# A change to a kernel

A Trainium2 kernel in Tile. Each change is traced through the code before it is run; then its result is given, and at the end why.

## The reference

~~~python
import math
import jax, jax.numpy as jnp
from jax import lax
import numpy as np
D_MODEL = 2048
BATCH = 1
SEQ = 256
DEPTH = 1
CHUNK = 64
Q_BLOCK = 128
EPS = 1e-6
ROPE_THETA = 10000.0
RET_HEADS = 8
RET_QK_DIM = 128
RET_V_DIM = 256
RET_QK_W = RET_HEADS * RET_QK_DIM
RET_V_W = RET_HEADS * RET_V_DIM
MLA_HEADS = 16
Q_LORA = 512
KV_LORA = 512
QK_NOPE = 128
QK_ROPE = 64
V_HEAD = 128
MLA_QK_DIM = QK_NOPE + QK_ROPE
MLA_V_W = MLA_HEADS * V_HEAD
D_FF = 4 * D_MODEL
IN_SPLITS = (RET_QK_W, RET_QK_W, RET_V_W, RET_V_W, Q_LORA, KV_LORA, QK_ROPE, D_MODEL, D_MODEL)
N_IN = sum(IN_SPLITS)
kernel_name = "hybrid_retention_mla_gated_encoder"
def _rmsnorm(x, g):
    x32 = x.astype(jnp.float32)
    y = x32 * lax.rsqrt(jnp.mean(x32 * x32, axis=-1, keepdims=True) + EPS)
    return (y * g.astype(jnp.float32)).astype(x.dtype)
def _rope(t, positions):
    half = t.shape[-1] // 2
    inv = ROPE_THETA ** (-jnp.arange(half, dtype=jnp.float32) / half)
    ang = positions.astype(jnp.float32)[..., None] * inv
    cos = jnp.cos(ang)[:, :, None, :]
    sin = jnp.sin(ang)[:, :, None, :]
    t32 = t.astype(jnp.float32)
    t1, t2 = t32[..., :half], t32[..., half:]
    out = jnp.concatenate([t1 * cos - t2 * sin, t2 * cos + t1 * sin], axis=-1)
    return out.astype(t.dtype)
def _retention(q, k, v):
    B, S, H, dk = q.shape
    dv = v.shape[-1]
    nc = S // CHUNK
    log_gamma = jnp.log(1.0 - 2.0 ** (-5.0 - jnp.arange(H, dtype=jnp.float32)))
    def to_chunks(t):
        return t.reshape(B, nc, CHUNK, H, t.shape[-1]).transpose(1, 0, 3, 2, 4)
    pos = jnp.arange(CHUNK, dtype=jnp.float32)
    lg = log_gamma[:, None]
    intra = jnp.exp(lg[..., None] * jnp.abs(pos[:, None] - pos[None, :]))
    q_dec = jnp.exp(lg * (pos + 1.0))
    k_dec = jnp.exp(lg * (CHUNK - 1.0 - pos))
    c_dec = jnp.exp(log_gamma * CHUNK)
    def step(state, inp):
        qi, ki, vi = inp
        s = jnp.einsum('bhnd,bhmd->bhnm', qi, ki) * intra
        o = (jnp.einsum('bhnm,bhme->bhne', s, vi)
             + jnp.einsum('bhnd,bhde->bhne', qi * q_dec[..., None], state))
        state = state * c_dec[:, None, None] + jnp.einsum(
            'bhmd,bhme->bhde', ki * k_dec[..., None], vi)
        return state, o
    state0 = jnp.zeros((B, H, dk, dv), jnp.float32)
    _, o = lax.scan(step, state0, (to_chunks(q), to_chunks(k), to_chunks(v)))
    return o.transpose(1, 0, 3, 2, 4).reshape(B, S, H, dv)
def _block_causal_attention(q, k, v, scale):
    B, S, H, dqk = q.shape
    nb = S // Q_BLOCK
    qb = q.reshape(B, nb, Q_BLOCK, H, dqk).transpose(1, 0, 2, 3, 4)
    key_chunk = jnp.arange(S) // CHUNK
    def one(args):
        qi, bi = args
        q_chunk = (bi * Q_BLOCK + jnp.arange(Q_BLOCK)) // CHUNK
        mask = key_chunk[None, :] <= q_chunk[:, None]
        s = jnp.einsum('bqhd,bkhd->bhqk', qi, k,
                       preferred_element_type=jnp.float32) * scale
        s = jnp.where(mask, s, -jnp.inf)
        p = jax.nn.softmax(s, axis=-1).astype(v.dtype)
        return jnp.einsum('bhqk,bkhe->bqhe', p, v)
    o = lax.map(one, (qb, jnp.arange(nb)))
    return o.transpose(1, 0, 2, 3, 4).reshape(B, S, H, v.shape[-1])
def _mixer(u, positions, w_in, ret_norm_g, w_ret_o, q_a_norm_g, w_q_b,
           kv_a_norm_g, w_kv_b, w_mla_o, w_out):
    B, S, _ = u.shape
    proj = u @ w_in
    offs = []
    acc = 0
    for w in IN_SPLITS[:-1]:
        acc += w
        offs.append(acc)
    (r_q, r_k, r_v, r_g, c_q, c_kv, k_pe, g_ret, g_mla) = jnp.split(proj, offs, axis=-1)
    rq = _rope(r_q.reshape(B, S, RET_HEADS, RET_QK_DIM), positions).astype(jnp.float32)
    rk = _rope(r_k.reshape(B, S, RET_HEADS, RET_QK_DIM), positions).astype(jnp.float32)
    rk = rk * (RET_QK_DIM ** -0.5)
    rv = r_v.reshape(B, S, RET_HEADS, RET_V_DIM).astype(jnp.float32)
    ry = _retention(rq, rk, rv)
    mu = jnp.mean(ry, axis=-1, keepdims=True)
    var = jnp.mean(jnp.square(ry - mu), axis=-1, keepdims=True)
    ry = ((ry - mu) * lax.rsqrt(var + EPS)).reshape(B, S, RET_V_W) * ret_norm_g.astype(jnp.float32)
    ry = ry.astype(u.dtype) * jax.nn.silu(r_g)
    y_ret = ry @ w_ret_o
    q = (_rmsnorm(c_q, q_a_norm_g) @ w_q_b).reshape(B, S, MLA_HEADS, MLA_QK_DIM)
    q_nope, q_pe = q[..., :QK_NOPE], _rope(q[..., QK_NOPE:], positions)
    kv = (_rmsnorm(c_kv, kv_a_norm_g) @ w_kv_b).reshape(B, S, MLA_HEADS, QK_NOPE + V_HEAD)
    k_nope, v = kv[..., :QK_NOPE], kv[..., QK_NOPE:]
    k_pe = _rope(k_pe.reshape(B, S, 1, QK_ROPE), positions)
    qf = jnp.concatenate([q_nope, q_pe], axis=-1)
    kf = jnp.concatenate([k_nope, jnp.broadcast_to(k_pe, (B, S, MLA_HEADS, QK_ROPE))], axis=-1)
    my = _block_causal_attention(qf, kf, v, MLA_QK_DIM ** -0.5)
    y_mla = my.reshape(B, S, MLA_V_W) @ w_mla_o
    merged = jax.nn.sigmoid(g_ret) * y_ret + jax.nn.sigmoid(g_mla) * y_mla
    return merged @ w_out
def setup_inputs(seed: int = 0) -> dict:
    key = jax.random.key(seed)
    ks = jax.random.split(key, 20)
    f32 = jnp.float32
    def nrm(k, shape, fan_in):
        return jax.random.normal(k, shape, f32) * (fan_in ** -0.5)
    def gain(k, shape):
        return 1.0 + 0.02 * jax.random.normal(k, shape, f32)
    x = jax.random.normal(ks[0], (BATCH, SEQ, D_MODEL), f32)
    start = jax.random.randint(ks[1], (BATCH, 1), 0, 4096, dtype=jnp.int32)
    positions = (start + jnp.arange(SEQ, dtype=jnp.int32)[None, :]).astype(jnp.int32)
    return {
        "x": x,
        "positions": positions,
        "norm_mix_g": gain(ks[2], (DEPTH, D_MODEL)),
        "w_in": nrm(ks[3], (DEPTH, D_MODEL, N_IN), D_MODEL),
        "ret_norm_g": gain(ks[4], (DEPTH, RET_V_W)),
        "w_ret_o": nrm(ks[5], (DEPTH, RET_V_W, D_MODEL), RET_V_W),
        "q_a_norm_g": gain(ks[6], (DEPTH, Q_LORA)),
        "w_q_b": nrm(ks[7], (DEPTH, Q_LORA, MLA_HEADS * MLA_QK_DIM), Q_LORA),
        "kv_a_norm_g": gain(ks[8], (DEPTH, KV_LORA)),
        "w_kv_b": nrm(ks[9], (DEPTH, KV_LORA, MLA_HEADS * (QK_NOPE + V_HEAD)), KV_LORA),
        "w_mla_o": nrm(ks[10], (DEPTH, MLA_V_W, D_MODEL), MLA_V_W),
        "w_out": nrm(ks[11], (DEPTH, D_MODEL, D_MODEL), D_MODEL),
        "norm_mlp_g": gain(ks[12], (DEPTH, D_MODEL)),
        "w_up": nrm(ks[13], (DEPTH, D_MODEL, D_FF), D_MODEL),
        "w_down": nrm(ks[14], (DEPTH, D_FF, D_MODEL), D_FF),
        "norm_f_g": gain(ks[15], (D_MODEL,)),
    }
def reference(x, positions, norm_mix_g, w_in, ret_norm_g, w_ret_o, q_a_norm_g, w_q_b,
              kv_a_norm_g, w_kv_b, w_mla_o, w_out, norm_mlp_g, w_up, w_down, norm_f_g):
    h = x
    for l in range(DEPTH):
        u = _rmsnorm(h, norm_mix_g[l])
        h = h + _mixer(u, positions, w_in[l], ret_norm_g[l], w_ret_o[l], q_a_norm_g[l],
                       w_q_b[l], kv_a_norm_g[l], w_kv_b[l], w_mla_o[l], w_out[l])
        z = _rmsnorm(h, norm_mlp_g[l]) @ w_up[l]
        h = h + jnp.square(jax.nn.relu(z)) @ w_down[l]
    return _rmsnorm(h, norm_f_g)
_drawn_inputs = setup_inputs
def setup_inputs(seed=0):
    import zlib
    import numpy as np
    out = dict(_drawn_inputs(seed))
    spreads = {}
    factors = {'norm_mix_g': 3.887,
     'ret_norm_g': 22.912,
     'q_a_norm_g': 24.533,
     'kv_a_norm_g': 26.908,
     'norm_mlp_g': 12.366,
     'norm_f_g': 20.905}
    for name, (base, spread) in spreads.items():
        noise = np.random.default_rng([zlib.crc32(name.encode()), seed]).standard_normal(out[name].shape)
        drawn = base * np.exp(spread * noise) if base else spread * noise
        out[name] = __import__('jax').numpy.asarray(drawn.astype(out[name].dtype))
    for name, factor in factors.items():
        out[name] = (out[name] * factor).astype(out[name].dtype)
    return out
~~~

## The kernel

This version passes the check below. Parts that the changes do not touch are left out, as marked.

~~~python
import math
from contextlib import ExitStack
import numpy as np
import concourse.bass as bass
import concourse.bacc as bacc
import concourse.tile as tile
from concourse import mybir
from concourse._compat import with_exitstack
from concourse.bass_utils import run_bass_kernel_spmd
F32 = mybir.dt.float32
F32R = mybir.dt.float32r
I32 = mybir.dt.int32
AF = mybir.ActivationFunctionType
ALU = mybir.AluOpType
P = 128
S = 256
D = 2048
KT = D // P
LORA = 512
LT = LORA // P
RH = 8
MH = 16
# ... lines 23 to 29 left out
INV_2PI = float(np.float32(1.0 / (2.0 * math.pi)))
C1 = 6.28125
C2 = float(np.float32(2.0 * math.pi - C1))
C3 = float(np.float32(2.0 * math.pi - C1 - C2))
V_MIX, V_RET, V_QA, V_KV, V_MLP = 0, 16, 32, 36, 40
N_VEC = 56
# ... lines 36 to 51 left out
def _decay():
    lg = np.log(1.0 - 2.0 ** (-5.0 - np.arange(RH)))[None, :, None, None]
# ... lines 54 to 61 left out
    return np.ascontiguousarray(d.reshape(P, RH, 256).astype(np.float32))
@with_exitstack
def block_kernel(ctx: ExitStack, tc: tile.TileContext, A):
    nc = tc.nc
    V, SC, G, PE = nc.vector, nc.scalar, nc.gpsimd, nc.tensor
    act = ctx.enter_context(tc.tile_pool(name="act", bufs=6))
    wp = ctx.enter_context(tc.tile_pool(name="wp", bufs=3))
    cp = ctx.enter_context(tc.tile_pool(name="cp", bufs=1))
    sm = ctx.enter_context(tc.tile_pool(name="sm", bufs=2))
    pmm = ctx.enter_context(tc.tile_pool(name="pmm", bufs=4, space=bass.MemoryType.PSUM))
    pat = ctx.enter_context(tc.tile_pool(name="pat", bufs=4, space=bass.MemoryType.PSUM))
    def big(name, dt=F32, shape=(P, KT, S)):
        return act.tile(list(shape), dt, tag="act16", name=name)
    class Pair:
        def __init__(self, name):
            self.t = [big(f"{name}{i}", F32R, (P, KT // 2, 2, S)) for i in range(2)]
        def both(self, k):
            return self.t[k // 8][:, k % 8].rearrange("p j n -> p (j n)")
        def hi(self, k, sl=slice(None)):
            return self.t[k // 8][:, k % 8, 0, sl]
        def lo(self, k, sl=slice(None)):
            return self.t[k // 8][:, k % 8, 1, sl]
        def span(self, k, n):
            b = self.t[k // 8][:, k % 8 : k % 8 + n]
            return b[:, :, 0], b[:, :, 1]
    class Lora:
        def __init__(self, t):
            self.t = t
        def both(self, k):
            return self.t[:, k].rearrange("p j n -> p (j n)")
        def hi(self, k, sl=slice(None)):
            return self.t[:, k, 0, sl]
        def lo(self, k, sl=slice(None)):
            return self.t[:, k, 1, sl]
    def mmps(name):
        return pmm.tile([P, 512], F32, tag="mm", name=name)
    def atps(name):
        return pat.tile([P, 512], F32, tag="at", name=name)
    uid = [0]
    def weights(src, shape):
        uid[0] += 1
        u = uid[0]
        raw = wp.tile(shape, F32, tag="raw", name=f"wr{u}")
        nc.sync.dma_start(raw, src)
        hi = wp.tile(shape, F32R, tag="hi", name=f"wh{u}")
        SC.copy(hi, raw)
        lo = wp.tile(shape, F32R, tag="lo", name=f"wl{u}")
        V.tensor_tensor(out=lo, in0=raw, in1=hi.bitcast(F32), op=ALU.subtract)
        return hi, lo
    def t_pass1(out, w, x, ks, start):
        for k in ks:
            PE.matmul(out, w[0][:, k], x.both(k), start=start and k == ks[0], stop=False)
    def t_pass2(out, w, x, ks, stop):
        for k in ks:
            PE.matmul(out[:, :S], w[1][:, k], x.hi(k), start=False, stop=stop and k == ks[-1])
    def t_tile(out, w, x, nk=KT):
        t_pass1(out, w, x, range(nk), True)
        t_pass2(out, w, x, range(nk), True)
    def t_unit(out, src, x):
        t_tile(out, weights(src, [P, KT, P]), x)
    def n_tile(out, w, x, t, k0, nk, start, stop):
        ts = slice(t * P, (t + 1) * P)
        for k in range(nk):
            PE.matmul(out, x.hi(k0 + k, ts), w[0][:, k], start=start and k == 0, stop=False)
            PE.matmul(out, x.lo(k0 + k, ts), w[0][:, k], start=False, stop=False)
        for k in range(nk):
            PE.matmul(out, x.hi(k0 + k, ts), w[1][:, k], start=False, stop=stop and k == nk - 1)
    def join(out, ps):
        t = sm.tile([P, S], F32, tag="join", bufs=2, name="join")
        SC.copy(t, ps[:, S:])
        V.tensor_tensor(out=out, in0=ps[:, :S], in1=t, op=ALU.add)
    def joined(ps):
        t = sm.tile([P, S], F32, tag="val", bufs=2, name="val")
        join(t, ps)
        return t
    def split(hi, lo, val, scale=None):
        if scale is None:
            SC.copy(hi, val)
            V.tensor_tensor(out=lo, in0=val, in1=hi.bitcast(F32), op=ALU.subtract)
        else:
            SC.activation(hi, val, AF.Copy, scale=scale)
# ... lines 143 to 152 stand in the diff
    for j in range(2):
        raw = wp.tile([P, KT, P], F32, tag="raw", name=f"fr{j}")
# ... lines 155 to 162 stand in the diff
        for k in range(k0, k1):
            split(x.hi(k), x.lo(k), xT[:, k], scale=vec[:, V_MIX + k : V_MIX + k + 1])
        for raw, hi, lo, ps in first:
            split(hi[:, ks], lo[:, ks], raw[:, ks])
# ... lines 167 to 211 stand in the diff
    for j in range(2):
        inv = con[:, C_INV + j : C_INV + j + 1]
        sgn = con[:, C_INV + 2 + j : C_INV + 3 + j]
        ang = ip.tile([P, S], F32, tag="ang", bufs=2, name=f"ang{j}")
        V.tensor_scalar(ang, posf, inv, None, op0=ALU.mult)
        kk = ip.tile([P, S], F32, tag="kk", bufs=2, name=f"kk{j}")
        V.tensor_scalar(kk, ang, INV_2PI, MAGIC, op0=ALU.mult, op1=ALU.add)
        V.tensor_scalar(kk, kk, MAGIC, None, op0=ALU.subtract)
        for cc in (C1, C2, C3):
            V.scalar_tensor_tensor(ang, in0=kk, scalar=-cc, in1=ang, op0=ALU.mult, op1=ALU.add)
        own = ip if j == 0 else cp
        cos = own.tile([P, S], F32, name=f"cos{j}")
        sin = own.tile([P, S], F32, name=f"sin{j}")
        V.scalar_tensor_tensor(kk, in0=ang, scalar=-1.0, in1=ang, op0=ALU.mult, op1=ALU.max)
        SC.activation(sin, ang, AF.Sin, scale=sgn)
        SC.activation(cos, kk, AF.Sin, scale=-1.0, bias=halfpi)
        cosx = cp.tile([P, S], F32, name=f"cosx{j}")
        sinx = cp.tile([P, S], F32, name=f"sinx{j}")
        V.tensor_tensor(out=cosx, in0=cos, in1=rxb, op=ALU.mult)
        V.tensor_tensor(out=sinx, in0=sin, in1=rxb, op=ALU.mult)
        tabs.append((cos, sin, cosx, sinx))
# ... lines 233 to 239 stand in the diff
                out=tmp[d : d + step], in0=ps[s : s + step], in1=sin[s : s + step], op=ALU.mult
            )
        V.tensor_tensor(out=out, in0=ps, in1=cos, op=ALU.mult)
        V.tensor_tensor(out=out, in0=out, in1=tmp, op=ALU.add)
# ... lines 244 to 251 stand in the diff
            rope(qk[:, j, h], ps, tabs[0][2], tabs[0][3], 64)
    rv = big("rv", shape=(P, 2, D))
    for c in range(4):
        pss = [mmps(f"rv{c}{t}") for t in range(2)]
        for kq in range(4):
            w = weights(A["w_rv"][4 * c + kq], [P, 4, 512])
            for t in range(2):
                n_tile(pss[t], w, x, t, 4 * kq, 4, kq == 0, kq == 3)
# ... lines 260 to 276 stand in the diff
            PE.matmul(pS[:, S:384], k[:, P:], q[:, P:], start=True, stop=True)
# ... lines 278 to 283 stand in the diff
            PE.matmul(pO[:, S:], sd[:, P:S], v0, start=True, stop=False)
            PE.matmul(pO[:, S:], sd[:, S:], v1, start=False, stop=True)
            on = rp.tile([P, 2, S], F32, tag="on", bufs=2, name=f"on{h}")
            mv = rp.tile([P, 2, 2], F32, tag="mv", bufs=2, name=f"mv{h}")
            rs = rp.tile([P, 2], F32, tag="rs", bufs=2, name=f"rsd{h}")
            for t in range(2):
                st = rp.tile([P, 6], F32, tag="st", bufs=2, name=f"st{h}{t}")
# ... lines 291 to 297 stand in the diff
                    pO[:, t * S : (t + 1) * S],
                    mv[:, t, 0:1],
                    rs[:, t : t + 1],
# ... lines 301 to 306 stand in the diff
                    o = j * S + t * P
                    PE.transpose(pT[:, o : o + P], on[:, t, j * P : (j + 1) * P], ident)
            for j in range(2):
                e = 2 * h + j
                V.scalar_tensor_tensor(
                    sg[:, j],
                    in0=pT[:, j * S : (j + 1) * S],
                    scalar=vec[:, V_RET + e : V_RET + e + 1],
                    in1=sg[:, j],
                    op0=ALU.mult,
# ... lines 317 to 422 stand in the diff
                for i in range(4):
# ... lines 424 to 451 stand in the diff
    for c in range(4):
        cs = slice(c * 512, (c + 1) * 512)
        pss = [mmps(f"wo{c}{t}") for t in range(2)]
        for kq in range(4):
# ... lines 456 to 488 stand in the diff
        (hi, lo), (dh, dl) = w, hs
        PE.matmul(pd[t][c], dh[:, ts], hi[:, cs], start=i == 0, stop=False)
        PE.matmul(pd[t][c], dh[:, ts], lo[:, cs], start=False, stop=False)
        PE.matmul(pd[t][c], dl[:, ts], hi[:, cs], start=False, stop=i == FT - 1)
    tail = []
    for i in range(FT):
        w = weights(A["w_down"][i], [P, D])
        dh = hp.tile([P, S], F32R, tag="dh", bufs=3, name=f"dh{i}")
        dl = hp.tile([P, S], F32R, tag="dl", bufs=3, name=f"dl{i}")
        split(dh, dl, hid[i // KT][:, i % KT])
        if i < FT - LAST:
            for t in range(2):
                for c in range(4):
                    down(i, t, c, w, (dh, dl))
        else:
            tail.append((i, w, (dh, dl)))
    gf = big("gf", shape=(P, D))
    nc.sync.dma_start(gf, A["norm_f_g"].partition_broadcast(P))
    for t in range(2):
        for c in range(4):
            cs = slice(c * 512, (c + 1) * 512)
            for i, w, hs in tail:
                down(i, t, c, w, hs)
            V.scalar_tensor_tensor(
                hn[:, t, cs], in0=pd[t][c], scalar=rh2[:, t : t + 1], in1=hn[:, t, cs],
                op0=ALU.mult, op1=ALU.add,
            )
            SC.activation(pd[t][c], hn[:, t, cs], AF.Square, accum_out=ssf[:, t, c : c + 1])
            V.tensor_tensor(out=hn[:, t, cs], in0=hn[:, t, cs], in1=gf[:, cs], op=ALU.mult)
        V.reduce_sum(rf[:, t : t + 1], ssf[:, t], axis=mybir.AxisListType.X)
        rms(rf[:, t : t + 1], rf[:, t : t + 1], D, 1)
        for c in range(4):
            cs = slice(c * 512, (c + 1) * 512)
            r = rf[:, t : t + 1]
            if c % 2 == 0:
                V.tensor_scalar(hn[:, t, cs], hn[:, t, cs], r, None, op0=ALU.mult)
            else:
                SC.activation(hn[:, t, cs], hn[:, t, cs], AF.Copy, scale=r)
            nc.sync.dma_start(A["out"][t * P : (t + 1) * P, cs], hn[:, t, cs])
def _t_units(w):
    k, n = w.shape
    return np.ascontiguousarray(w.reshape(k // P, P, n // P, P).transpose(2, 1, 0, 3))
def _n_units(w):
    k, n = w.shape
    u = w.reshape(k // 512, 4, P, n // 512, 512).transpose(3, 0, 2, 1, 4)
    return np.ascontiguousarray(u.reshape(-1, P, 4, 512))
def _cols(v):
    return np.asarray(v).reshape(-1, P).T
def kernel(x, positions, norm_mix_g, w_in, ret_norm_g, w_ret_o, q_a_norm_g, w_q_b,
           kv_a_norm_g, w_kv_b, w_mla_o, w_out, norm_mlp_g, w_up, w_down, norm_f_g):
    x2 = np.ascontiguousarray(np.asarray(x).reshape(S, D))
    w_in = np.asarray(w_in)[0]
    offs = np.cumsum([1024, 1024, 2048, 2048, 512, 512, 64, 2048])
    s_rq, s_rk, s_rv, s_rg, s_cq, s_ckv, s_kpe, s_gret, s_gmla = np.split(w_in, offs, axis=1)
    qb = np.asarray(w_q_b)[0].reshape(LORA, MH, 192)
    kvb = np.asarray(w_kv_b)[0].reshape(LORA, MH, 256)
    def four(w):
        u = _t_units(np.ascontiguousarray(w).reshape(LORA, -1))
        return np.ascontiguousarray(u.reshape(-1, 4, P, LT, P).transpose(0, 2, 1, 3, 4))
    rqk = np.stack([_t_units(s_rq), _t_units(s_rk)], axis=1).reshape(16, P, KT, P)
    ins = {
        "x": x2,
        "xt": np.ascontiguousarray(x2.reshape(S, KT, P).transpose(2, 1, 0)),
        "positions": np.ascontiguousarray(np.asarray(positions).reshape(S)),
        "vec": np.ascontiguousarray(
            np.concatenate(
                [_cols(v) for v in (norm_mix_g, ret_norm_g, q_a_norm_g, kv_a_norm_g, norm_mlp_g)], axis=1
            )
        ),
        "con": _consts(),
        "dec": _decay(),
        "w_rqk": rqk,
        "w_rv": _n_units(s_rv),
        "w_rg": _t_units(s_rg),
        "w_gret": _t_units(s_gret),
        "w_ret_o": _t_units(np.asarray(w_ret_o)[0]),
        "w_cq": _t_units(s_cq),
        "w_ckv": _t_units(s_ckv),
        "w_kpe": _t_units(np.concatenate([s_kpe, s_kpe], axis=1))[0],
        "w_gmla": _t_units(s_gmla),
        "w_qpe": four(qb[:, :, 128:]),
        "w_qn": four(qb[:, :, :128]),
        "w_kn": four(kvb[:, :, :128]),
        "w_v": _n_units(np.ascontiguousarray(kvb[:, :, 128:]).reshape(LORA, D)),
        "w_mla_o": _t_units(np.asarray(w_mla_o)[0]),
        "w_out": _n_units(np.asarray(w_out)[0]),
        "w_up": _t_units(np.asarray(w_up)[0]),
        "w_down": np.ascontiguousarray(np.asarray(w_down)[0].reshape(FT, P, D)),
        "norm_f_g": np.ascontiguousarray(np.asarray(norm_f_g).reshape(D)),
    }
    nc = bacc.Bacc("TRN2", target_bir_lowering=False, num_devices=1)
    A = {
        n: nc.dram_tensor(n, a.shape, mybir.dt.from_np(a.dtype), kind="ExternalInput").ap()
        for n, a in ins.items()
    }
    A["out"] = nc.dram_tensor("out", (S, D), F32, kind="ExternalOutput").ap()
    with tile.TileContext(nc) as tc:
        block_kernel(tc, A)
    res = run_bass_kernel_spmd(nc, [ins], core_ids=[0])
    return np.asarray(res.results[0]["out"]).reshape(1, S, D)
~~~

## The check

Each version is built for the chip and then run in the instruction-level simulator with its race detector on. The run must end, and the outputs must be finite and agree with the reference within bounds. A version can fail by a data race, a semaphore race, a deadlock, NaN or inf, wrong values, a read of memory that it has not written, or a refusal by the build. The simulator fills memory that was never written with NaN and refuses most reads of bytes that still belong to an earlier tile. Tile gives a tile its slot at its first write; tiles of one tag take their slots in the order in which the code first writes them, while other ready work may be reordered; a deadlock over slots is found when the kernel is built. The race detector takes semaphore waits and drains, with what follows from them, as order. Queue order serves between TensorE's matmuls and transposes, except in the row-tile case below; on another engine it does not order a compute instruction's write after an earlier compute instruction's read, whatever the distance. It also counts as data races, when nothing orders them, two engines on one PSUM bank and 32-partition quadrant, reads included; two matmuls from different row tiles of one tiling mode into one bank and quadrant; and two Pool instructions in which different Q7 cores both read or both write the same 16 partitions, the cores being counted from each operand's start partition. A wait on an engine's compute instruction covers its earlier compute instructions. Most reads of SBUF or PSUM bytes last written under another tensor's name are refused, padding included.

## Change 1, to the kernel above

~~~diff
--- before.py
+++ after.py
@@ -143,10 +143,19 @@
             V.scalar_tensor_tensor(
                 lo, in0=val, scalar=scale, in1=hi.bitcast(F32), op0=ALU.mult, op1=ALU.subtract
             )
-    vec = cp.tile([P, N_VEC], F32, name="vec")
-    nc.sync.dma_start(vec, A["vec"])
+    ones = cp.tile([P, P], F32, name="ones")
+    G.memset(ones, 1.0)
+    negh = cp.tile([P, 2], F32, name="negh")
+    G.memset(negh, -0.5)
+    halfpi = cp.tile([P, 1], F32, name="halfpi")
+    G.memset(halfpi, math.pi / 2.0)
+    warm = cp.tile([P, 1], F32, name="warm")
+    SC.activation(warm, halfpi, AF.Copy)
+    rctx = ExitStack()
+    rope_pool = rctx.enter_context(tc.tile_pool(name="rope", bufs=2))
     ictx = ExitStack()
     ip = ictx.enter_context(tc.tile_pool(name="ip", bufs=1))
+    vec = cp.tile([P, N_VEC], F32, name="vec")
     xT = big("xT")
     x = Pair("x")
     first = []
@@ -155,8 +164,10 @@
         hi = wp.tile([P, KT, P], F32R, tag="hi", name=f"fh{j}")
         lo = wp.tile([P, KT, P], F32R, tag="lo", name=f"fl{j}")
         first.append((raw, hi, lo, mmps(f"first{j}")))
-    for k0, k1 in ((0, 2), (2, 4), (4, 8), (8, 12), (12, 16)):
+    for k0, k1 in ((0, 1), (1, 2), (2, 4), (4, 8), (8, 12), (12, 16)):
         ks = slice(k0, k1)
+        if k0 == 0:
+            nc.sync.dma_start(vec, A["vec"])
         nc.sync.dma_start(xT[:, ks], A["xt"][:, ks])
         for j, (raw, hi, lo, ps) in enumerate(first):
             nc.sync.dma_start(raw[:, ks], A["w_rqk"][j, :, ks])
@@ -167,45 +178,41 @@
         for raw, hi, lo, ps in first:
             t_pass1(ps, (hi, lo), x, range(k0, k1), k0 == 0)
             t_pass2(ps, (hi, lo), x, range(k0, k1), k1 == KT)
-    ones = cp.tile([P, P], F32, name="ones")
-    G.memset(ones, 1.0)
-    negh = cp.tile([P, 2], F32, name="negh")
-    G.memset(negh, -0.5)
-    halfpi = cp.tile([P, 1], F32, name="halfpi")
-    G.memset(halfpi, math.pi / 2.0)
+    for q in range(4):
+        c = xT[:, 4 * q : 4 * q + 4]
+        G.tensor_tensor(out=c, in0=c, in1=c, op=ALU.mult)
+    qk1 = [mmps("qk10"), mmps("qk11")]
+    t_unit(qk1[0], A["w_rqk"][2], x)
+    for n in (8, 4, 2, 1):
+        V.tensor_tensor(out=xT[:, :n], in0=xT[:, :n], in1=xT[:, n : 2 * n], op=ALU.add)
     con = cp.tile([P, N_CONST], F32, name="con")
     nc.sync.dma_start(con, A["con"])
     posi = ip.tile([P, S], I32, name="posi")
     nc.sync.dma_start(posi, A["positions"].partition_broadcast(P))
     ident = con[:, C_ID : C_ID + P]
     mask = con[:, C_MASK : C_MASK + 384]
-    for q in range(4):
-        c = xT[:, 4 * q : 4 * q + 4]
-        G.tensor_tensor(out=c, in0=c, in1=c, op=ALU.mult)
-    for n in (8, 4, 2, 1):
-        G.tensor_tensor(out=xT[:, :n], in0=xT[:, :n], in1=xT[:, n : 2 * n], op=ALU.add)
     def rms(out, ss, n, width):
         V.tensor_scalar(out, ss, 1.0 / n, EPS, op0=ALU.mult, op1=ALU.add)
         G.tensor_tensor(out=out, in0=out, in1=negh[:, :width], op=ALU.pow)
     def token_rms(sq, n, name):
         pc = atps(f"{name}c")
         for t in range(2):
-            for k, q in enumerate(sq):
-                PE.matmul(
-                    pc[:, t : t + 1], q[:, t * P : (t + 1) * P], ones[:, :1],
-                    start=k == 0, stop=k == len(sq) - 1,
-                )
+            PE.matmul(pc[:, t : t + 1], sq[:, t * P : (t + 1) * P], ones[:, :1], start=True, stop=True)
         r = cp.tile([P, 2], F32, name=f"{name}r")
         rms(r, pc[:, :2], n, 2)
+        rr = rope_pool.tile([P, 2, P], F32, tag="rr", name=f"{name}d")
+        for t in range(2):
+            V.tensor_scalar(rr[:, t], ones, r[:, t : t + 1], None, op0=ALU.mult)
+        return r, rr
+    def token_spread(rr, name):
         pb = atps(f"{name}b")
         for t in range(2):
-            rr = sm.tile([P, P], F32, tag="rr", bufs=1, name=f"{name}{t}")
-            V.tensor_scalar(rr, ones, r[:, t : t + 1], None, op0=ALU.mult)
-            PE.matmul(pb[:, t * P : (t + 1) * P], rr, ident, start=True, stop=True)
-        return r, pb
-    rx, pb = token_rms([xT[:, 0]], D, "rx")
+            PE.matmul(pb[:, t * P : (t + 1) * P], rr[:, t], ident, start=True, stop=True)
+        return pb
+    rx, rr = token_rms(xT[:, 0], D, "rx")
+    t_unit(qk1[1], A["w_rqk"][3], x)
     rxb = cp.tile([P, S], F32, name="rxb")
-    V.tensor_copy(rxb, pb[:, :S])
+    V.tensor_copy(rxb, token_spread(rr, "rx")[:, :S])
     posf = ip.tile([P, S], F32, name="posf")
     V.tensor_copy(posf, posi)
     tabs = []
@@ -233,7 +240,7 @@
     ictx.close()
     def rope(out, ps, cos, sin, step):
         ps = joined(ps)
-        tmp = sm.tile([P, S], F32, tag="rope", bufs=2, name="rope")
+        tmp = rope_pool.tile([P, S], F32, tag="rope", name="rope")
         for d in range(0, P, step):
             s = d + step if (d // step) % 2 == 0 else d - step
             V.tensor_tensor(
@@ -244,8 +251,8 @@
     qk = big("qk", shape=(P, 2, RH, S))
     for h in range(RH):
         for j in range(2):
-            if h == 0:
-                ps = first[j][3]
+            if h < 2:
+                ps = (first[j][3], qk1[j])[h]
             else:
                 ps = mmps(f"qk{h}{j}")
                 t_unit(ps, A["w_rqk"][2 * h + j], x)
@@ -260,17 +267,29 @@
         for t in range(2):
             SC.activation(rv[:, t, c * 512 : (c + 1) * 512], pss[t], AF.Copy, scale=rx[:, t : t + 1])
     ry = Pair("ry")
+    def gate(out, ps):
+        join(out, ps)
+        V.tensor_tensor(out=out, in0=out, in1=rxb, op=ALU.mult)
+        SC.activation(out, out, AF.Sigmoid)
+    def gate_unit(i):
+        pg = mmps(f"gr{i}")
+        t_unit(pg, A["w_gret"][i], x)
+        gate(m1[:, i], pg)
     with tc.tile_pool(name="rp", bufs=1) as rp:
         dec = rp.tile([P, RH, 256], F32, name="dec")
         nc.sync.dma_start(dec, A["dec"])
-        for h in range(RH):
-            sg = rp.tile([P, 2, S], F32, tag="sg", bufs=2, name=f"sg{h}")
-            for j in range(2):
-                pg = mmps(f"rg{h}{j}")
-                t_unit(pg, A["w_rg"][2 * h + j], x)
-                join(sg[:, j], pg)
-                V.tensor_tensor(out=sg[:, j], in0=sg[:, j], in1=rxb, op=ALU.mult)
-            SC.activation(sg, sg, AF.Silu)
+        sgs, sds, ons = {}, {}, {}
+        def ret_gate(u):
+            h, j = divmod(u, 2)
+            if j == 0:
+                sgs[h] = rp.tile([P, 2, S], F32, tag="sg", bufs=2, name=f"sg{h}")
+            pg = mmps(f"rg{u}")
+            t_unit(pg, A["w_rg"][u], x)
+            o = sgs[h][:, j]
+            join(o, pg)
+            V.tensor_tensor(out=o, in0=o, in1=rxb, op=ALU.mult)
+            SC.activation(o, o, AF.Silu)
+        def ret_scores(h):
             q, k = qk[:, 0, h], qk[:, 1, h]
             pS = atps(f"rs{h}")
             PE.matmul(pS[:, :S], k[:, :P], q, start=True, stop=True)
@@ -278,6 +297,9 @@
             sd = rp.tile([P, 384], F32, tag="sd", bufs=2, name=f"sd{h}")
             V.tensor_tensor(out=sd[:, :S], in0=pS[:, :S], in1=dec[:, h], op=ALU.mult)
             V.tensor_tensor(out=sd[:, S:], in0=pS[:, S:384], in1=dec[:, h, :P], op=ALU.mult)
+            sds[h] = sd
+        def ret_values(h):
+            sd = sds.pop(h)
             pO = atps(f"ro{h}")
             v0, v1 = (rv[:, t, h * S : (h + 1) * S] for t in range(2))
             PE.matmul(pO[:, :S], sd[:, :P], v0, start=True, stop=True)
@@ -291,7 +313,7 @@
                 V.bn_stats(st, pO[:, t * S : (t + 1) * S])
                 V.bn_aggr(mv[:, t], st)
             V.tensor_scalar(rs, mv[:, :, 1], EPS, None, op0=ALU.add)
-            G.tensor_tensor(out=rs, in0=rs, in1=negh[:, :2], op=ALU.pow)
+            G.tensor_tensor(out=rs, in0=rs, in1=negh, op=ALU.pow)
             for t in range(2):
                 V.tensor_scalar(
                     on[:, t],
@@ -301,6 +323,9 @@
                     op0=ALU.subtract,
                     op1=ALU.mult,
                 )
+            ons[h] = on
+        def ret_out(h):
+            on, sg = ons.pop(h), sgs.pop(h)
             pT = atps(f"rt{h}")
             for j in range(2):
                 for t in range(2):
@@ -317,106 +342,131 @@
                     op1=ALU.mult,
                 )
             split(*ry.span(2 * h, 2), sg)
-    def gate(out, ps):
-        join(out, ps)
-        V.tensor_tensor(out=out, in0=out, in1=rxb, op=ALU.mult)
-        SC.activation(out, out, AF.Sigmoid)
-    m1 = big("m1")
+        for h in range(RH):
+            ret_gate(2 * h)
+            ret_scores(h)
+            if h:
+                ret_out(h - 1)
+            ret_gate(2 * h + 1)
+            ret_values(h)
+        m1 = big("m1")
+        gate_unit(0)
+        ret_out(RH - 1)
     for i in range(KT):
-        pg, py = mmps(f"gr{i}"), mmps(f"yr{i}")
-        t_unit(pg, A["w_gret"][i], x)
-        gate(m1[:, i], pg)
+        if i:
+            gate_unit(i)
+        py = mmps(f"yr{i}")
         t_unit(py, A["w_ret_o"][i], ry)
         V.tensor_tensor(out=m1[:, i], in0=joined(py), in1=m1[:, i], op=ALU.mult)
     with ExitStack() as mctx:
         cc = big("cc", F32R, shape=(P, 2 * LT, 2, S))
         kpe = cp.tile([P, S], F32, name="kpe")
-        with tc.tile_pool(name="lp", bufs=1) as lp:
-            for s, (w, g) in enumerate((("w_cq", V_QA), ("w_ckv", V_KV))):
-                ct = lp.tile([P, LT, S], F32, tag="ct", bufs=2, name=f"ct{s}")
-                sq = lp.tile([P, LT, S], F32, tag="sq", bufs=1, name=f"sq{s}")
-                for i in range(LT):
-                    pc = mmps(f"c{s}{i}")
-                    t_unit(pc, A[w][i], x)
-                    join(ct[:, i], pc)
-                    V.tensor_tensor(out=ct[:, i], in0=ct[:, i], in1=rxb, op=ALU.mult)
-                    SC.activation(sq[:, i], ct[:, i], AF.Square)
-                _, pb = token_rms([sq[:, k] for k in range(LT)], LORA, f"c{s}")
-                for k in range(LT):
-                    V.tensor_tensor(out=ct[:, k], in0=ct[:, k], in1=pb[:, :S], op=ALU.mult)
-                    o = cc[:, LT * s + k]
-                    split(o[:, 0], o[:, 1], ct[:, k], scale=vec[:, g + k : g + k + 1])
-            pk = mmps("pk")
-            t_unit(pk, A["w_kpe"], x)
-            rope(kpe, pk, tabs[1][2], tabs[1][3], 32)
-        mp = mctx.enter_context(tc.tile_pool(name="mp", bufs=1))
+        lp = ExitStack()
+        lpool = lp.enter_context(tc.tile_pool(name="lp", bufs=1))
+        cts, rrs = [], []
+        def lora_unit(s):
+            ct = lpool.tile([P, LT, S], F32, name=f"ct{s}")
+            sq = lpool.tile([P, LT, S], F32, tag="sq", name=f"sq{s}")
+            for i in range(LT):
+                pc = mmps(f"c{s}{i}")
+                t_unit(pc, A[("w_cq", "w_ckv")[s]][i], x)
+                join(ct[:, i], pc)
+                V.tensor_tensor(out=ct[:, i], in0=ct[:, i], in1=rxb, op=ALU.mult)
+                SC.activation(sq[:, i], ct[:, i], AF.Square)
+            for n in (2, 1):
+                V.tensor_tensor(out=sq[:, :n], in0=sq[:, :n], in1=sq[:, n : 2 * n], op=ALU.add)
+            cts.append((ct, sq))
+        def lora_norm(s):
+            rrs.append(token_rms(cts[s][1][:, 0], LORA, f"c{s}")[1])
+        def lora_split(s):
+            ct = cts[s][0]
+            pb = token_spread(rrs[s], f"c{s}")
+            for k in range(LT):
+                g = (V_QA, V_KV)[s] + k
+                V.tensor_tensor(out=ct[:, k], in0=ct[:, k], in1=pb[:, :S], op=ALU.mult)
+                o = cc[:, LT * s + k]
+                split(o[:, 0], o[:, 1], ct[:, k], scale=vec[:, g : g + 1])
+        lora_unit(0)
+        pk = mmps("pk")
+        t_unit(pk, A["w_kpe"], x)
+        rope(kpe, pk, tabs[1][2], tabs[1][3], 32)
+        lora_norm(0)
+        lora_unit(1)
+        lora_split(0)
         gm = big("gm")
         for i in range(KT):
             pg = mmps(f"gm{i}")
             t_unit(pg, A["w_gmla"][i], x)
             gate(gm[:, i], pg)
+            if i == 0:
+                lora_norm(1)
+            if i == 1:
+                lora_split(1)
+                lp.close()
+                mp = mctx.enter_context(tc.tile_pool(name="mp", bufs=1))
         my = Pair("my")
-        heads = [None] * MH
-        qpes = [None] * 2
-        pend = []
-        def stage1(h):
+        heads, probs, outs = {}, {}, {}
+        def mla_scores(h):
             qn, kn, v, i = heads[h]
-            qpe = qpes[h // 8][:, (h % 8) // 2]
+            qpe = set0[:, 3, (h // 2) % 4]
             b = slice(64 * (h % 2), 64 * (h % 2) + 64)
             pS = atps(f"ms{h}")
             PE.matmul(pS[:, :P], qn[:, i, :P], kn[:, i, :P], start=True, stop=False)
             PE.matmul(pS[:, :P], qpe[b, :P], kpe[b, :P], start=False, stop=True)
             PE.matmul(pS[:, P:384], qn[:, i, P:], kn[:, i], start=True, stop=False)
             PE.matmul(pS[:, P:384], qpe[b, P:], kpe[b], start=False, stop=True)
-            pr = mp.tile([P, 384], F32, tag="pr", bufs=2, name=f"pr{h}")
+            pr = mp.tile([P, 384], F32, tag="pr", bufs=3, name=f"pr{h}")
             mx = mp.tile([P, 4], F32, tag="mx", bufs=4, name=f"mx{h}")
-            for j, sl in enumerate((slice(0, P), slice(P, 384))):
-                V.tensor_tensor(out=pr[:, sl], in0=pS[:, sl], in1=mask[:, sl], op=ALU.add)
+            parts = (slice(0, P), slice(P, 384))
+            V.tensor_tensor(out=pr, in0=pS[:, :384], in1=mask, op=ALU.add)
+            for j, sl in enumerate(parts):
                 V.reduce_max(mx[:, j : j + 1], pr[:, sl], axis=mybir.AxisListType.X)
             V.tensor_scalar(mx[:, :2], mx[:, :2], -QK_SCALE, None, op0=ALU.mult)
-            for j, sl in enumerate((slice(0, P), slice(P, 384))):
+            for j, sl in enumerate(parts):
                 SC.activation(
                     pr[:, sl], pr[:, sl], AF.Exp, scale=QK_SCALE, bias=mx[:, j : j + 1],
                     accum_out=mx[:, 2 + j : 3 + j],
                 )
             V.reciprocal(mx[:, 2:], mx[:, 2:])
-            for j, sl in enumerate((slice(0, P), slice(P, 384))):
+            for j, sl in enumerate(parts):
                 V.tensor_scalar(pr[:, sl], pr[:, sl], mx[:, 2 + j : 3 + j], None, op0=ALU.mult)
-            return pr
-        def stage2(h, pr, pm):
-            qn, kn, v, i = heads[h]
+            probs[h] = pr
+        def mla_turn(h):
+            pr = probs[h]
             pT = atps(f"mt{h}")
             for b in range(3):
                 PE.transpose(pT[:, b * P : (b + 1) * P], pr[:, b * P : (b + 1) * P], ident)
             pt = mp.tile([P, 384], F32, tag="pt", bufs=2, name=f"pt{h}")
             SC.copy(pt, pT[:, :384])
+            probs[h] = pt
+        def mla_values(h):
+            qn, kn, v, i = heads[h]
+            pt = probs.pop(h)
+            if h % 2 == 0:
+                outs[h // 2] = atps(f"my{h}")
+            pm = outs[h // 2]
             o = (h % 2) * S
             es = slice(i * P, (i + 1) * P)
             PE.matmul(pm[:, o : o + P], v[:, 0, es], pt[:, :P], start=True, stop=True)
             PE.matmul(pm[:, o + P : o + S], v[:, 0, es], pt[:, P:S], start=True, stop=False)
             PE.matmul(pm[:, o + P : o + S], v[:, 1, es], pt[:, S:], start=False, stop=True)
-        def flush(pend):
-            pm = None
-            for h, pr in pend:
-                if h % 2 == 0:
-                    pm = atps(f"my{h}")
-                stage2(h, pr, pm)
-                if h % 2 == 1:
-                    pv = pm.rearrange("p (j n) -> p j n", j=2)
-                    split(*my.span(h - 1, 2), pv)
+            if h % 2 == 1:
+                pv = outs.pop(h // 2).rearrange("p (j n) -> p j n", j=2)
+                split(*my.span(h - 1, 2), pv)
         cq, ckv = Lora(cc[:, :LT]), Lora(cc[:, LT:])
         set0 = big("set0", shape=(P, 4, 4, S))
         set1 = mp.tile([P, 3, 4, S], F32, name="set1")
-        for g in range(4):
+        mg = Pair("mg")
+        mo = {}
+        def mla_projections(g):
             cur = (set0, set1)[g % 2]
-            if g % 2 == 0:
-                qpe = set0[:, 3]
-                w = weights(A["w_qpe"][g // 2], [P, 4, LT, P])
-                for i in range(4):
-                    ps = mmps(f"qp{g}{i}")
-                    t_tile(ps, (w[0][:, i], w[1][:, i]), cq, LT)
-                    rope(qpe[:, i], ps, tabs[1][0], tabs[1][1], 32)
-                qpes[g // 2] = qpe
+            j0 = 2 * (g % 2)
+            w = weights(A["w_qpe"][g // 2, :, j0 : j0 + 2], [P, 2, LT, P])
+            for i in range(2):
+                ps = mmps(f"qp{g}{i}")
+                t_tile(ps, (w[0][:, i], w[1][:, i]), cq, LT)
+                rope(set0[:, 3, j0 + i], ps, tabs[1][0], tabs[1][1], 32)
+                yield
             qn, kn = cur[:, 0], cur[:, 1]
             for dst, src, xx in ((qn, "w_qn", cq), (kn, "w_kn", ckv)):
                 w = weights(A[src][g], [P, 4, LT, P])
@@ -424,28 +474,66 @@
                     ps = mmps(f"{src}{g}{i}")
                     t_tile(ps, (w[0][:, i], w[1][:, i]), xx, LT)
                     join(dst[:, i], ps)
+                    yield
             v = cur[:, 2].rearrange("p (t a) n -> p t (a n)", t=2)
             w = weights(A["w_v"][g], [P, LT, 512])
             for t in range(2):
                 ps = mmps(f"v{g}{t}")
                 n_tile(ps, w, ckv, t, 0, LT, True, True)
                 V.tensor_copy(v[:, t], ps)
+                yield
             for i in range(4):
                 heads[4 * g + i] = (qn, kn, v, i)
-            for h2 in range(2):
-                pend = [(h, stage1(h)) for h in (4 * g + 2 * h2, 4 * g + 2 * h2 + 1)]
-                flush(pend)
-        mg = Pair("mg")
+        def mla_out_begin():
+            for i in range(3):
+                mo[i] = mmps(f"mo{i}"), weights(A["w_mla_o"][i], [P, KT, P])
+                for k in range(0, 12, 4):
+                    t_pass1(*mo[i], my, range(k, k + 4), k == 0)
+                    t_pass2(*mo[i], my, range(k, k + 4), False)
+                    yield
+        def mla_attention(g):
+            plan = {}
+            for i in range(4):
+                for slot, fn in ((2 * i, mla_scores), (2 * i + 4, mla_turn), (2 * i + 6, mla_values)):
+                    plan.setdefault(slot, []).append((fn, 4 * g + i))
+            for slot in range(max(plan) + 1):
+                for fn, h in plan.get(slot, ()):
+                    fn(h)
+                yield
+        def interleave(a, b):
+            for _ in a:
+                next(b, None)
+            for _ in b:
+                pass
+        for g in range(4):
+            interleave(mla_projections(g), mla_attention(g - 1) if g else iter(()))
+        interleave(mla_out_begin(), mla_attention(3))
         for i in range(KT):
-            pm = mmps(f"mo{i}")
-            t_unit(pm, A["w_mla_o"][i], my)
+            if i in mo:
+                t_pass1(*mo[i], my, range(12, KT), False)
+                t_pass2(*mo[i], my, range(12, KT), True)
+                pm = mo[i][0]
+            else:
+                pm = mmps(f"mo{i}")
+                t_unit(pm, A["w_mla_o"][i], my)
             t = joined(pm)
             V.tensor_tensor(out=t, in0=t, in1=gm[:, i], op=ALU.mult)
             V.tensor_tensor(out=t, in0=t, in1=m1[:, i], op=ALU.add)
             split(mg.hi(i), mg.lo(i), t)
+    rctx.close()
     hn = big("hn", shape=(P, 2, D))
     nc.sync.dma_start(hn, A["x"].rearrange("(t p) d -> p t d", p=P))
     hT = Pair("hT")
+    def mlp_turn(c):
+        for jj in range(2):
+            pT = atps(f"ht{c}{jj}")
+            for j in range(2):
+                kt = 4 * c + 2 * jj + j
+                for t in range(2):
+                    o = j * S + t * P
+                    PE.transpose(pT[:, o : o + P], hn[:, t, kt * P : (kt + 1) * P], ident)
+                g = vec[:, V_MLP + kt : V_MLP + kt + 1]
+                split(hT.hi(kt), hT.lo(kt), pT[:, j * S : (j + 1) * S], scale=g)
     hp = ctx.enter_context(tc.tile_pool(name="hp", bufs=1))
     ssh = cp.tile([P, 2, 4], F32, name="ssh")
     rh2 = cp.tile([P, 2], F32, name="rh2")
@@ -456,33 +544,37 @@
             w = weights(A["w_out"][4 * c + kq], [P, 4, 512])
             for t in range(2):
                 n_tile(pss[t], w, mg, t, 4 * kq, 4, kq == 0, kq == 3)
+            if kq == 0 and c:
+                mlp_turn(c - 1)
         for t in range(2):
             V.tensor_tensor(out=hn[:, t, cs], in0=pss[t], in1=hn[:, t, cs], op=ALU.add)
             SC.activation(pss[t], hn[:, t, cs], AF.Square, accum_out=ssh[:, t, c : c + 1])
-        for jj in range(2):
-            pT = atps(f"ht{c}{jj}")
-            for j in range(2):
-                kt = 4 * c + 2 * jj + j
-                for t in range(2):
-                    o = j * S + t * P
-                    PE.transpose(pT[:, o : o + P], hn[:, t, kt * P : (kt + 1) * P], ident)
-                g = vec[:, V_MLP + kt : V_MLP + kt + 1]
-                split(hT.hi(kt), hT.lo(kt), pT[:, j * S : (j + 1) * S], scale=g)
     for t in range(2):
         V.reduce_sum(rh2[:, t : t + 1], ssh[:, t], axis=mybir.AxisListType.X)
     V.tensor_scalar(rh2, rh2, 1.0 / D, EPS, op0=ALU.mult, op1=ALU.add)
     V.reciprocal(rh2, rh2)
+    up = {}
+    for i in range(2):
+        up[i] = mmps(f"z{i}"), weights(A["w_up"][i], [P, KT, P])
+        t_pass1(*up[i], hT, range(12), True)
+        if i == 0:
+            mlp_turn(3)
     hid = [big(f"hid{i}") for i in range(3)]
     hid.append(hp.tile([P, KT, S], F32, name="hid3"))
     for i in range(FT):
-        pz = mmps(f"z{i}")
-        t_unit(pz, A["w_up"][i], hT)
+        if i in up:
+            pz = up[i][0]
+            t_pass1(*up[i], hT, range(12, KT), False)
+            t_pass2(*up[i], hT, range(KT), True)
+        else:
+            pz = mmps(f"z{i}")
+            t_unit(pz, A["w_up"][i], hT)
         z = joined(pz)
         V.scalar_tensor_tensor(hid[i // KT][:, i % KT], in0=z, scalar=0.0, in1=z, op0=ALU.max, op1=ALU.mult)
     pd = [[(mmps if t == 0 else atps)(f"dn{t}{c}") for c in range(4)] for t in range(2)]
     ssf = cp.tile([P, 2, 4], F32, name="ssf")
     rf = cp.tile([P, 2], F32, name="rf")
-    LAST = 3
+    LAST = 2
     def down(i, t, c, w, hs):
         ts = slice(t * P, (t + 1) * P)
         cs = slice(c * 512, (c + 1) * 512)
~~~

### Trace

1. Hunks in order.
- Setup: `ones`, `negh`, `halfpi` move up; new `warm`; new pool `rope_pool` (bufs 2); `vec` DMA moves into the load loop, whose first chunk is split.
- Squares: xT folds move from Pool to Vector; `qk1` takes two "mm" banks early; `token_rms` is divided into norm and `token_spread`, with tag "rr".
- Retention: split into `ret_gate`, `ret_scores`, `ret_values`, `ret_out`; `m1` is born one step earlier.
- Lora: `ct0`, `ct1`, shared `sq`; `lora_norm(1)` and `lora_split(1)` are deferred into the `gm` loop.
- MLA: generators, `pr` bufs 3, `qpe` kept in `set0[:, 3]`, three `mo` banks begun early.
- MLP: `mlp_turn` deferred; `up` begins two units; `LAST = 2`.

2. Start. `vec` is written at `if k0 == 0: nc.sync.dma_start(vec, A["vec"])`, ahead of the first `split(... scale=vec[...])`. `halfpi` is memset before `warm` reads it. Chunks (0,1), (1,2), (2,4), ... (12,16) cover 16 tiles once, with start at k=0 and stop at k=15.

3. Are there enough "mm" banks? first0, first1, qk10 and qk11 fill all four. The next is `mmps("qk20")`, after `rope` has read first0. That rope needs `tabs`, which need `rxb`, which needs only `atps` banks and `qk1`'s neighbours on PE. No circle forms. Weight sets: fr0, fr1 and the third for unit 2; unit 3 takes fr0's slot after its matmuls. The data are right too: `(first[j][3], qk1[j])[h]` with h=1 matches units 2 and 3, which is `2 * h + j`.

4. xT folding: n=8 adds slices 8..15 to 0..7, then 4, 2, 1; slice 0 holds the sum. Both SBUF operands start at partition 0. `token_rms` uses one matmul per column t. The second `start=True` clears bits, not data (the Trainium skill, PSUM page), so column 0 survives. `rr[:, t]` against `ident` gives r[n] in each row, as before.

5. act16 slots, six. xT, x0, x1, qk, rv, ry0 fill them. ry1 is first written in `ret_out(4)` and takes xT's slot, whose last reader was the rx matmul. m1 is first written in `gate_unit(0)`, ahead of `ret_out(7)`: does a slot exist? qk's last readers are in `ret_scores(7)` and rv's in `ret_values(7)`, both earlier in code and needing nothing from m1. m1 gets qk's slot.

6. Retention rotation at h=3: `ret_gate(6)` writes sg3 while sg2 is live; sg1 was finished by `ret_out(1)` in trip 2. `ret_out(2)` frees sg2 before sg4. Two slots serve. `sd` is popped in the same trip. on3 is written after `ret_out(2)` read on2. The last trip leaves on7 and sg7 for `ret_out(RH - 1)`, still inside `rp`. Both halves of sg have Silu applied by `ret_gate` 2h and 2h+1 before that read.

7. Lora. Do `ct0` and `ct1` share the one buffer of a pool with bufs=1, since no tag is given? If they did, ct1 would wait on ct0's readers in `lora_split(0)`, which come later. The passing code makes `cosx = cp.tile([P, S], F32, name=f"cosx{j}")` twice in a bufs=1 pool and uses both later, so differently named tiles are separate there. `sq` is shared: `lora_norm(0)` reads sq0 before `lora_unit(1)` writes sq1. Sum: sq[0:2] += sq[2:4], then 0 += 1; correct. `lora_norm(1)` at i=0 precedes `lora_split(1)` at i=1, and `lp.close()` follows it. `mp` opens afterwards, in stack order.

8. Later act16 slots. After the yr loop: x0, x1, m1 live; cc and gm join them. x is freed after the gmla loop; set0, my0, my1 bring the count to six. mg0, mg1 are first written only in the last loop, when set0 and cc are finished by `mla_attention(3)` and `mla_projections(3)`. Count six again. Then hn, hT0, hT1 and hid0..2: six; gf takes a freed hT slot.

9. Does a projection overwrite operands still in use? g=1 writes set1 and `set0[:, 3, 2:4]`, while attention(0) reads set0 0..2 and `(h // 2) % 4` = 0, 1. g=2 writes set0 and qpe 0, 1 while attention(1) reads set1 and 2, 3. g=3 mirrors g=1. `interleave` drains attention(g-1) before the next g. The DMA `[g // 2, :, j0 : j0 + 2]` gives [P,2,LT,P], and head h belongs to unit h//8, tile (h//2)%4, which agrees. `heads` is filled when the generator is exhausted, before its attention starts.

10. Attention slots: scores at 2i, turn at 2i+4, values at 2i+6. Slot 4 runs turn(0) then scores(2); slot 6 runs values(0), turn(1), scores(3); slot 8 values(1), turn(2); slot 12 values(3). At most three `pr` tiles are live against three, and pt0 is consumed in slot 6 before pt1 is made. `pm` lives from slot 6 to slot 8; the other "at" tiles pass through the remaining banks. Each `pm` pair is split once the odd head is done. The mask add over 384 columns reads bytes all written by the four matmuls.

11. `mla_out_begin` reads my tiles 0..11; heads 0..11 were written by attentions 0..2. It keeps three "mm" banks and three hi/lo sets, against four and three. `mla_attention(3)` asks for neither tag. In the last loop i=0 finishes mo0 before unit 3 needs a set. Only k=0 has start, and k=12..15 close the sum. Each product occurs once.

12. MLP. `mlp_turn(c - 1)` reads hn columns 512(c-1).., updated in the former c trip. up0 and up1 `t_pass1` over k<12 use turns 0..2; turn 3 is issued before `range(12, KT)` reads. Two weight sets held leave one. `t_pass2` covers all 16 once. With `LAST = 2` the tail is i=62, 63: stop stays on i=63, and two sets are held of three.

13. Space, since 168 KiB sits in act and wp. Above cp, the former peak is sm 6656 + hp (16384+3072+3072) = 29184 bytes. The new mp phase has sm 4096 + rope_pool 4096 + set1 12288 + pr 4608 + pt 3072 + mx 128 = 28288. The rp phase is 8192 + 19648 = 27840. The hp phase is 26624, as `rctx.close()` precedes it. cp grows by 32 for `warm`, so every total is below one that fitted. PSUM stays at eight banks.

14. Engines: Pool takes only SBUF operands; PSUM operands go to Vector and Scalar, one tensor each. The 64-row qpe matmuls in one bank use the same rows for both column ranges. Banks change hands only after Vector or Scalar readers.

15. No fault was found. The riskiest new access is `gate_unit(0)` writing m1 before `ret_out(7)`; it is closed by `ret_scores(h)` of trip 7, qk's last read, coming earlier. Next is the held trio of `mo` sets, closed by attention(3) requesting no weights. The forecast is a pass.

Verdict before the run: it passes the check (chance of passing: 88 in 100).

### Result

The version passed the check.

## Why change 1 passed

A near version gave wrong values:

~~~text
output 0 (1, 256, 2048): relative error 1.231e-01 (under 2e-2 is asked for); farthest at (0, 15, 1265): 12.020581245422363 for -12.614624977111816
~~~

From that version to this one:

~~~diff
--- before.py
+++ after.py
@@ -409,5 +409,5 @@
         def mla_scores(h):
             qn, kn, v, i = heads[h]
-            qpe = heads[h // 8 * 8, "pe"][:, (h % 8) // 2]
+            qpe = set0[:, 3, (h // 2) % 4]
             b = slice(64 * (h % 2), 64 * (h % 2) + 64)
             pS = atps(f"ms{h}")
@@ -461,13 +461,11 @@
         def mla_projections(g):
             cur = (set0, set1)[g % 2]
-            if g % 2 == 0:
-                qpe = set0[:, 3]
-                w = weights(A["w_qpe"][g // 2], [P, 4, LT, P])
-                for i in range(4):
-                    ps = mmps(f"qp{g}{i}")
-                    t_tile(ps, (w[0][:, i], w[1][:, i]), cq, LT)
-                    rope(qpe[:, i], ps, tabs[1][0], tabs[1][1], 32)
-                    yield
-                heads[4 * g, "pe"] = qpe
+            j0 = 2 * (g % 2)
+            w = weights(A["w_qpe"][g // 2, :, j0 : j0 + 2], [P, 2, LT, P])
+            for i in range(2):
+                ps = mmps(f"qp{g}{i}")
+                t_tile(ps, (w[0][:, i], w[1][:, i]), cq, LT)
+                rope(set0[:, 3, j0 + i], ps, tabs[1][0], tabs[1][1], 32)
+                yield
             qn, kn = cur[:, 0], cur[:, 1]
             for dst, src, xx in ((qn, "w_qn", cq), (kn, "w_kn", ckv)):
~~~

The place most easily broken is `set0[:, 3]`, one buffer holding four rope tiles. The change overlaps its rewriting with the previous group's attention through `interleave(mla_projections(g), mla_attention(g - 1) ...)`.

What keeps it right is `j0 = 2 * (g % 2)`. Projections(2) write tiles 0 and 1, while attention(1), heads 4 to 7, reads `(h // 2) % 4` = 2, 3. Groups 1 and 3 write tiles 2 and 3 while tiles 0 and 1 are read.

The near version wrote all four tiles when `g % 2 == 0`. At g=2, `mla_scores(4)` runs in slot 0, before tile 2 is rewritten. Tile 2 is rewritten before slot 2, where `mla_scores(5)` runs, and tile 3 before slots 4 and 6, where `mla_scores(6)` and `mla_scores(7)` run. Heads 5, 6 and 7 therefore meet the rope queries of heads 13, 14 and 15.

Tile keeps the order in which the code writes and reads, so nothing races and the values stay finite: relative error 1.231e-01. The message names no head; the attribution comes from the code. The deciding rule is code order on a reused buffer.

On a chip. No chip run of this version is shown, and a pass in the simulator leaves that open.

The trace in hindsight. The forecast was right. Step 9 decided it: it set the tiles written by each `mla_projections(g)` against those read by `mla_attention(g - 1)`, and found them disjoint. Step 15 named `gate_unit(0)` as the riskiest access, although the near version shows it was the `set0[:, 3]` reuse that step 9 had closed. Step 7 rested on the passing kernel's naming of `cosx`, and step 12's 62, 63 on a left-out `FT`, which 8192 / 128 = 64 supports. The pass settles the doubts about slots, `ct0` with `ct1`, and space for this build and the simulator.

To carry over. When a producer of the next group is interleaved with a consumer of the previous one, list for each trip which parts of a shared buffer are written and which are still to be read in code order; automatic ordering keeps that order even when it is the wrong one.
